# Transformer block: attention, windowed pooling and a product-key expert layer

A Trainium2 kernel in raw Bass, and a series of changes to it. Each change is traced through the code, then its result is given.

Weight tiles are numbered in one sequence and pass through a ring of four slots: SP loads `w_raw`, ACT rounds it to `w_hi` in `cut_hi`, Pool forms the remainder `w_lo` in `cut_lo`, and PE's `tile` multiplies with both halves. The counters `w_hi_done`, `w_lo_done`, `w_used` and `acc_free` order that ring by tile number. After attention, pooling and the output projection, the kernel scores product keys, keeps sixteen experts per head and token, and moves their indices and gates into `iT`, `jT` and `gT` with PE transposes. DVE then builds one-hot columns in `oh_i` and `oh_g`, PE sums them into gate matrices group by group, and ACT copies these to `stage` for storage in DRAM. The gelu activations of the first blocks are stored in DRAM too, and the closing loops multiply activations by gates and combine them with `expert_v`.

## The inputs

The reference program's inputs, by name, type and shape:

~~~text
x: float32 [1, 512, 1024]
norm_mix: float32 [1, 1024]
w_in: float32 [1, 1024, 2048]
w_pool: float32 [1, 4, 128, 128]
pool_scale: float32 [1, 512]
w_out: float32 [1, 1024, 1024]
norm_ffn: float32 [1, 1024]
w_query: float32 [1, 1024, 2048]
sub_keys: float32 [1, 8, 2, 128, 128]
expert_u: float32 [1, 16384, 1024]
expert_v: float32 [1, 16384, 1024]
norm_final: float32 [1024]
~~~

## The kernel

This version passes the check below. Parts that the changes do not touch are left out, as marked.

~~~python
from contextlib import ExitStack
import concourse.bass as bass
from concourse import mybir
ALU = mybir.AluOpType
ACT = mybir.ActivationFunctionType
AX = mybir.AxisListType
F32 = mybir.dt.float32
F32R = mybir.dt.float32r
U32 = mybir.dt.uint32
P = 128
D = 1024
T = 512
KD = D // P
TC = T // P
HEADS = 8
HD = 64
PH = 8
TOPK = 16
NEG = -1e30
EPS = 1e-6
WINDOWS = (2, 4, 8, 16)
PAD = 16
N_IN, N_OUT, N_Q = 12, 8, 16
S_OUT = N_IN
S_Q = S_OUT + N_OUT
B_PICK = 8
U_AMONG_Q = 16
U_BEHIND_Q = B_PICK * 4 - U_AMONG_Q
S_UQ = S_Q + N_Q + U_AMONG_Q
S_U = S_Q + N_Q
RING = 4
BT = 4
NBLK = P // BT
STG = 64
NSTG = T // STG
GRP = 4
SG = STG // GRP
AHEAD = 2
STORED = B_PICK + NSTG
TURNS_U = NBLK - STORED
LOOP_U = TURNS_U - 4
OUT_BANKS = 4
Y_BANK, ACC_BANK = 0, OUT_BANKS
def peer_block(nc, xT, w_qkp, w_v, w_pool, w_outq, w_uq, sub_keysT, expert_uT, expert_v, vecs, consts, outT):
    gates_dram = nc.dram_tensor("gates_dram", [NSTG, P, P * STG], F32, kind="Internal").ap()
    gelu_dram = nc.dram_tensor("gelu_dram", [STORED, P, BT * T], F32, kind="Internal").ap()
    ctx = ExitStack()
    with ctx:
        def sem(name):
            return ctx.enter_context(nc.semaphore(name))
        base = (nc.sbuf_base + 63) // 64 * 64
        top = nc.sbuf_usable_end
        arena = ctx.enter_context(nc.sbuf_tensor("arena", [P, (top - base - 64) // 4], F32))
        def at(name, shape, dt, offset):
            n = 4
            for s in shape[1:]:
                n *= s
            n = (n + 31) // 32 * 32
            assert base + offset + n <= top - 64, (name, offset + n)
            return nc.alloc_sbuf_tensor_at(name, shape, dt, offset=base + offset), offset + n
        o = 0
        x1T, o = at("x1T", [P, KD, T], F32, o)
        act_hi, o = at("act_hi", [P, KD, T], F32R, o)
        act_lo, o = at("act_lo", [P, KD, T], F32R, o)
        w_raw, o = at("w_raw", [P, RING, KD, P], F32, o)
        w_hi, o = at("w_hi", [P, RING, KD, P], F32R, o)
        v_hi2, _ = at("v_hi2", [P, BT, T], F32R, o - 4 * RING * KD * P)
        v_lo2, _ = at("v_lo2", [P, BT, T], F32R, o)
        w_lo, o = at("w_lo", [P, RING, KD, P], F32R, o)
        ident, o = at("ident", [P, P], F32, o)
        iota, o = at("iota", [P, P], F32, o)
        vec_sb, o = at("vec_sb", [P, 3 * KD + 4], F32, o)
        ones, o = at("ones", [P, P], F32, o)
        eps_sb, o = at("eps_sb", [P, 8], F32, o)
        iT, o = at("iT", [P, T], F32, o)
        jT, o = at("jT", [P, T], F32, o)
        gT, o = at("gT", [P, T], F32, o)
        pT, _ = at("pT", [P, 2, TC, T], F32, o)
        geluT, o = at("geluT", [P, AHEAD, BT, T], F32, o)
        R = o
        v_raw, o = at("v_raw", [P, 2, BT, T], F32, R)
        v_hi, o = at("v_hi", [P, BT, T], F32R, o)
        v_lo, o = at("v_lo", [P, BT, T], F32R, o)
        c_hi, o = at("c_hi", [P, 2, BT, T], F32R, o)
        c_lo, o = at("c_lo", [P, 2, BT, T], F32R, o)
        gate_in, o = at("gate_in", [P, 2, NSTG, BT, STG], F32, o)
        sq, o = at("sq", [P, KD, T], F32, R)
        std, o = at("std", [P, T], F32, o)
        var, o = at("var", [P, T], F32, o)
        rstd, o = at("rstd", [P, T], F32, o)
        tnw, o = at("tnw", [P, T], F32, o)
        rstd2, o = at("rstd2", [P, T], F32, o)
        RN = o
        qkT, o = at("qkT", [P, 8, T], F32, R)
        v_tok, o = at("v_tok", [P, TC, T], F32, RN)
# ... lines 96 to 103 left out
        RM = o
# ... lines 105 to 107 left out
        AW = 10 * P
        SLOTS = 3
        pr, o = at("pr", [P, SLOTS, AW], F32, RM)
        wpl, o = at("wpl", [P, 4, P], F32, o)
        lvl, _ = at("lvl", [P, 2, PAD + T], F32, R + 16 * 1024)
        ptmp, o = at("ptmp", [P, 4, T], F32, o)
        skT, o = at("skT", [P, 2 * PH, P], F32, RN)
        q2, o = at("q2", [P, 2, T], F32, o)
        topv, o = at("topv", [P, 2, TC, TOPK], F32, o)
        topi, o = at("topi", [P, 2, TC, TOPK], U32, o)
        tmp8, o = at("tmp8", [P, TC, P], F32, o)
        cand, o = at("cand", [P, TC, TOPK, TOPK], F32, o)
        tmpc, o = at("tmpc", [P, TC, TOPK * TOPK], F32, o)
        pos, o = at("pos", [P, TC, TOPK], U32, o)
        kk, o = at("kk", [P, 2, TC, TOPK], U32, o)
        best, o = at("best", [P, TC, PH, TOPK], F32, o)
        kf, o = at("kf", [P, 2, TC, PH, TOPK], F32, o)
        tf, o = at("tf", [P, 2, TC, PH, TOPK], F32, o)
        ij, o = at("ij", [P, 2, TC, PH, TOPK], F32, o)
        gsum, o = at("gsum", [P, TC, PH], F32, o)
        oh16, _ = at("oh16", [P, 2, PH, TOPK, TOPK], F32, R)
        stage, o = at("stage", [P, 2, P, STG], F32, R)
        oh_i, o = at("oh_i", [P, 4, GRP, P], F32, o)
        oh_g, o = at("oh_g", [P, 4, GRP, P], F32, o)
        ps = ctx.enter_context(nc.psum_tensor("ps", [P, 8, T], F32))
        x_in = [sem(f"x_in{q}") for q in range(4)]
        const_in = sem("const_in")
        w_in_sem = [sem(f"w_in{r}") for r in range(RING)]
        wv_in = [sem(f"wv_in{r}") for r in range(4)]
        pool_w_in = sem("pool_w_in")
        keys_in = sem("keys_in")
        v_in = [sem("v_in0"), sem("v_in1")]
        gate_in_sem = [sem("gate_in0"), sem("gate_in1")]
        gelu_out = [sem("gelu_out0"), sem("gelu_out1")]
        gelu_in = [sem("gelu_in0"), sem("gelu_in1")]
        stage_out = [sem("stage_out0"), sem("stage_out1")]
        out_done = sem("out_done")
        w_hi_done = sem("w_hi_done")
        w_lo_done = sem("w_lo_done")
        w_used = sem("w_used")
        acc_free = sem("acc_free")
        consts_set = sem("consts_set")
# ... lines 150 to 170 left out
        o_lo = sem("o_lo")
        sums_done = sem("sums_done")
        pooled_done = sem("pooled_done")
        pmix_done = sem("pmix_done")
        pscaled = sem("pscaled")
        pmix_hi = sem("pmix_hi")
        pmix_lo = sem("pmix_lo")
        sc_done = sem("sc_done")
        sc_used = sem("sc_used")
        cand_done = sem("cand_done")
        ohk_done = sem("ohk_done")
        ohk_mul = sem("ohk_mul")
        ij_done = sem("ij_done")
        shifted = sem("shifted")
        g_exp = sem("g_exp")
        gates_done = sem("gates_done")
        tr_done = sem("tr_done")
        tr_out = sem("tr_out")
        oh_done = sem("oh_done")
        oh_used = sem("oh_used")
        gate_out = sem("gate_out")
        v_hi_done = sem("v_hi_done")
        v_lo_done = sem("v_lo_done")
        c_mul = sem("c_mul")
        c_hi_done = sem("c_hi_done")
        c_lo_done = sem("c_lo_done")
        y_done = sem("y_done")
        y_out = sem("y_out")
        dve_self = sem("dve_self")
        final_done = sem("final_done")
        block = ctx.enter_context(nc.Block())
        S_AT = ((0, 0), (1, 0), (0, P), (2, 0))
        P_AT = (0, P, 3 * P, 6 * P)
        def w_source(s):
            if s < S_OUT:
                return w_qkp[s]
            if s < S_Q:
                return w_outq[s - S_OUT]
            if s < S_UQ:
                pair, r = divmod(s - S_Q, 4)
                return w_uq[2 * pair + r] if r < 2 else expert_uT[2 * pair + r - 2]
            return expert_uT[s - S_U]
        def last_of(block):
            return S_Q + 8 * block + 7 if block < U_AMONG_Q // BT else S_U + BT * block + BT - 1
        @block.sync
        def _(sp):
            def load_w(s, src=None, first=False):
                if not first:
                    sp.wait_ge(w_lo_done, s - RING + 1)
                slot = s % RING if isinstance(s, int) else None
                sp.dma_start(w_raw[:, slot], w_source(s)).then_inc(w_in_sem[slot], 16)
            for q in range(4):
                sp.dma_start(x1T[:, 2 * q:2 * q + 2], xT[:, 2 * q:2 * q + 2]).then_inc(x_in[q], 16)
# ... lines 224 to 226 left out
            sp.dma_start(ident[:], consts[:, 0:P]).then_inc(const_in, 16)
            sp.dma_start(iota[:], consts[:, P:2 * P]).then_inc(const_in, 16)
            sp.dma_start(cnt[:], consts[:, 2 * P:2 * P + T]).then_inc(const_in, 16)
            sp.dma_start(negm[:], consts[:, 2 * P + T:2 * P + 2 * T]).then_inc(const_in, 16)
# ... lines 231 to 245 left out
            def store_gelu(block, par, last):
                sp.wait_ge(acc_free, last + 1)
                sp.dma_start(gelu_dram[bass.ds(block, 1)].rearrange("o p n -> (o p) n"),
                             geluT[:, par].rearrange("p j t -> p (j t)")).then_inc(gelu_out[par], 16)
# ... lines 250 to 255 left out
            def load_u(n, t):
                sp.wait_ge(w_lo_done, S_U + n * BT + t - RING + 1)
                sp.dma_start(w_raw[:, t], expert_uT[bass.ds(n * BT + t, 1)].rearrange(
                    "o p k m -> (o p) k m")).then_inc(w_in_sem[t], 16)
            with sp.Fori(0, NSTG // 2) as i:
                for b in range(2):
# ... lines 262 to 264 left out
                    store_gelu(c + B_PICK, b, c * BT + (S_U + B_PICK * BT + 3))
                    sp.wait_ge(gate_out, c * SG + (SG + OUT_BANKS))
                    sp.dma_start(gates_dram[bass.ds(c, 1)].rearrange("o p n -> (o p) n"),
                                 stage[:, b].rearrange("p j t -> p (j t)")).then_inc(stage_out[b], 16)
            def load_gates(n, par):
                src = gates_dram[:, :, bass.ds(n * (BT * STG), BT * STG)].rearrange(
                    "c i (j t) -> i c (j t)", t=STG)
                sp.dma_start(gate_in[:, par].rearrange("p c j t -> p c (j t)"), src).then_inc(gate_in_sem[par], 16)
            def load_gelu(n, par):
                sp.dma_start(geluT[:, par].rearrange("p j t -> p (j t)"),
                             gelu_dram[bass.ds(n, 1)].rearrange("o p n -> (o p) n")).then_inc(gelu_in[par], 16)
            def load_v(n, half):
                src = expert_v.rearrange("(i j) d -> i j d", j=P)[:, bass.ds(n * BT, BT), half * T:(half + 1) * T]
                sp.dma_start(v_raw[:, half], src).then_inc(v_in[half], 16)
# ... lines 279 to 290 left out
            for b in range(2):
                sp.wait_ge(gelu_out[b], 16 * (STORED // 2))
            def step(q, blk, par, nxt, nxt2, loads, stored=False):
                if nxt2 is not None:
                    sp.wait_ge(c_mul, q + 1)
# ... lines 296 to 311 left out
            def block_of(q):
                return q + STORED if q < TURNS_U else q - TURNS_U
# ... lines 314 to 331 left out
        def _(pool):
            pool.memset(ones[:], 1.0).then_inc(consts_set, 1)
            pool.memset(eps_sb[:], EPS).then_inc(consts_set, 1)
            pool.memset(zp[:, :, 0:PAD], 0.0).then_inc(consts_set, 1)
            def cut_lo(s, slot, checked=True):
                if checked:
                    pool.wait_ge(w_used, s - RING + 1)
                pool.wait_ge(w_hi_done, s + 1)
                pool.tensor_tensor(w_lo[:, slot], w_raw[:, slot], w_hi[:, slot].bitcast(F32),
                                   ALU.subtract).then_inc(w_lo_done, 1)
            for s in range(S_OUT + RING):
                cut_lo(s, s % RING, s >= RING)
# ... lines 344 to 353 left out
                    if l == 0 and g:
                        pool.wait_ge(pooled_done, 3 * g)
                    dst = lvl[:, l % 2]
                    pool.tensor_tensor(dst[:, lo:PAD + T], src[:, lo:PAD + T], src[:, lo - w:PAD + T - w],
                                       ALU.add).then_inc(sums_done, 1)
                    done += 1
                    src = dst
            for h in range(HEADS):
                pool.wait_ge(rden_done, h + 1)
                for i in range(TC):
                    a = pr[:, h % SLOTS, P_AT[i]:P_AT[i] + (i + 1) * P]
                    pool.tensor_scalar(a, a, rden[:, h % SLOTS, i:i + 1], None, ALU.mult).then_inc(p_norm, 1)
            for s in range(S_OUT + RING, S_UQ + RING):
                cut_lo(s, s % RING)
            for tc in range(TC):
                pool.wait_ge(ohk_done, tc + 1)
                pool.tensor_tensor(oh16[:, 0], oh16[:, 0], tf[:, 0, tc].unsqueeze(2).broadcast_to(
                    [P, PH, TOPK, TOPK]), ALU.mult).then_inc(ohk_mul, 1)
                for t in range(U_BEHIND_Q // TC):
                    s = S_UQ + RING + U_BEHIND_Q // TC * tc + t
                    cut_lo(s, s % RING)
            with pool.Fori(B_PICK + 1, NBLK) as n:
                for t in range(BT):
                    cut_lo(n * BT + (S_U + t), t)
        @block.scalar
        def _(act):
            def cut_hi(s, slot, uses):
                act.wait_ge(w_in_sem[slot], uses * 16)
                if not (isinstance(s, int) and s < RING):
                    act.wait_ge(w_used, s - RING + 1)
                act.activation(w_hi[:, slot], w_raw[:, slot], ACT.Copy).then_inc(w_hi_done, 1)
            def square(k):
                act.activation(sq[:, k], x1T[:, k], ACT.Square).then_inc(sq_done, 1)
            def root(n):
                act.wait_ge(ssq_done, n + 1)
                act.activation(std[:], ps[:, 6], ACT.Sqrt, scale=1.0 / D, bias=eps_sb[:, 0:1]).then_inc(std_done, 1)
            def high_of_normed(n):
                for k in range(KD):
                    act.wait_ge(normed, n * KD + k + 1)
                    act.activation(act_hi[:, k], sq[:, k], ACT.Copy).then_inc(act_hi_done, 1)
            act.wait_ge(consts_set, 3)
            for k in range(KD):
# ... lines 396 to 401 left out
            for s in range(N_IN):
# ... lines 403 to 405 left out
                out = qkT[:, s] if s < 8 else zp[:, s - 8, PAD:PAD + T]
                act.activation(out, ps[:, ACC_BANK + s % 2], ACT.Copy).then_inc(acc_free, 1)
                cut_hi(s + RING, (s + RING) % RING, (s + RING) // RING + 1)
            for k in range(KD):
                act.wait_ge(wv_in[k % 4], 16 * (k // 4 + 1))
                if k >= 4:
                    act.wait_ge(wv_used, k - 3)
                act.activation(wv_hi[:, k % 4], wv_raw[:, k % 4], ACT.Copy).then_inc(wv_hi_done, 1)
            act.wait_ge(wv_used, KD)
            for tc in range(TC):
                act.activation(v_tok[:, tc], ps[:, tc], ACT.Copy).then_inc(vtok_done, 1)
            def exps(h):
                act.wait_ge(nb_done, h + 1)
                for i in range(TC):
                    a = pr[:, h % SLOTS, P_AT[i]:P_AT[i] + (i + 1) * P]
                    act.activation(a, a, ACT.Exp, scale=HD ** -0.5, bias=nb[:, h % SLOTS, i:i + 1]).then_inc(p_exp, 1)
            def transposed_out(h):
                for i in range(TC):
                    act.wait_ge(pt_done, h * TC + i + 1)
                    if i == 0 and h >= 2:
                        act.wait_ge(o_done, h - 1)
                    act.activation(pT[:, h % 2, 0:i + 1, i * P:(i + 1) * P],
                                   ps[:, (3, 6)[i % 2], 0:(i + 1) * P].rearrange("p (a b) -> p a b", b=P),
                                   ACT.Copy).then_inc(pt_out, 1)
            def head_out(h):
                act.wait_ge(o_done, h + 1)
                b = HD * (h % 2)
                act.activation(act_hi[b:b + HD, h // 2], ps[b:b + HD, 7], ACT.Copy).then_inc(o_hi, 1)
            for h in range(HEADS + 3):
                if 2 <= h < HEADS + 2:
# ... lines 436 to 440 left out
            for g in range(4):
                act.wait_ge(pscaled, g + 1)
                act.activation(act_hi[:, 4 + g], ptmp[:, g], ACT.Copy).then_inc(pmix_hi, 1)
            for s in range(S_OUT, S_Q):
                if s >= S_OUT + 2:
# ... lines 446 to 453 left out
            high_of_normed(1)
            def gelu(u, slot, s, free=None):
                act.wait_ge(w_used, s + 1)
                if free is not None:
                    act.wait_ge(gelu_out[slot], free)
                act.activation(geluT[:, slot, u], ps[:, ACC_BANK + u % 2], ACT.Gelu).then_inc(acc_free, 1)
            for s in range(S_Q, S_UQ + (B_PICK * BT - U_AMONG_Q)):
                pair, part = divmod(s - S_Q, 4)
                if s < S_UQ and part < 2:
                    hp = 2 * pair + part
                    act.wait_ge(w_used, s + 1)
                    if hp >= 2:
                        act.wait_ge(sc_done, hp - 1)
                    act.activation(q2[:, hp % 2], ps[:, ACC_BANK + s % 2], ACT.Copy).then_inc(acc_free, 1)
                else:
                    u = 2 * pair + part - 2 if s < S_UQ else s - S_U
                    blk = u // BT
                    gelu(u % BT, blk % 2, s, 16 * (blk // 2) if u % BT == 0 and blk >= 2 else None)
                cut_hi(s + RING, (s + RING) % RING, (s + RING) // RING + 1)
            act.wait_ge(shifted, 1)
            act.activation(best[:], best[:], ACT.Exp).then_inc(g_exp, 1)
            act.wait_ge(tr_done, 1)
            act.activation(iT[:], ps[:, 0], ACT.Copy).then_inc(tr_out, 1)
            act.activation(jT[:], ps[:, 1], ACT.Copy).then_inc(tr_out, 1)
            act.activation(gT[:], ps[:, 2], ACT.Copy).then_inc(tr_out, 1)
            act.wait_ge(tr_out, 3)
            act.nop().then_inc(gate_out, OUT_BANKS)
            def gate_sums_out(c, b, first):
                if not first:
                    act.wait_ge(stage_out[b], 16 * (c // 2) if isinstance(c, int) else c_half[0] * 16)
                for g in range(SG):
                    act.wait_ge(oh_used, c * SG + (g + 1))
                    act.activation(stage[:, b, :, g * GRP:(g + 1) * GRP].rearrange("p j t -> p t j"),
                                   ps[:, g % 4].rearrange("p (t j) -> p t j", j=P), ACT.Copy).then_inc(gate_out, 1)
                    if g % 4 == 3:
                        t = g // 4
                        s = c * BT + (S_U + B_PICK * BT + t)
                        half = c // 2 if isinstance(c, int) else c_half[0]
                        gelu(t, b, s, (half + B_PICK // 2) * 16 if t == 0 else None)
                        cut_hi(s + BT, t, c + (S_U // RING + B_PICK + 2))
            c_half = [None]
            gate_sums_out(0, 0, True)
            gate_sums_out(1, 1, True)
            with act.Fori(1, NSTG // 2) as i:
                c_half[0] = i
                for b in range(2):
                    gate_sums_out(i * 2 + b, b, False)
            def cut_v(n, half):
                act.wait_ge(v_in[half], (n + 1) * 16)
                act.activation(v_hi[:], v_raw[:, half], ACT.Copy).then_inc(v_hi_done, 1)
            def cut_c(n, par):
                act.wait_ge(c_mul, n + 1)
                act.activation(c_hi[:, par], geluT[:, par], ACT.Copy).then_inc(c_hi_done, 1)
            def cut_v2(q):
                act.wait_ge(v_in[1], (q + 1) * 16)
                act.activation(v_hi2[:], v_raw[:, 1], ACT.Copy).then_inc(v_hi_done, 1)
            def tiles_between(q, half, cut):
                for t in (2 * half, 2 * half + 1):
                    s = q * BT + (S_U + (STORED + AHEAD) * BT + t)
                    if t == 0:
                        act.wait_ge(c_lo_done, q + 1)
                    gelu(t, par_of[0], s)
                    if cut:
                        cut_hi(s + BT, t, q + (S_U // RING + STORED + AHEAD + 2))
# ... lines 518 to 528 left out
            def step(q, par, tiles, cut):
                par_of[0] = par
                cut_c(q + 1, 1 - par)
                act.wait_ge(y_done, q * 8 + 4)
                cut_v(q, 1)
                if tiles:
                    tiles_between(q, 0, cut)
                act.wait_ge(y_done, q * 8 + 8)
                cut_v(q + 1, 0)
                if tiles:
                    tiles_between(q, 1, cut)
# ... lines 540 to 544 left out
            def stored_step(q, par, last):
                cut_v2(q)
                if not last:
                    cut_c(q + 1, 1 - par)
                act.wait_ge(y_done, q * 8 + 4)
                if not last:
                    cut_v(q + 1, 0)
                    act.wait_ge(y_done, q * 8 + 8)
# ... lines 553 to 562 left out
        def _(pe):
            def three(out, w, sl, m, start, stop):
                (wh, wl), (mh, ml) = w, m
                pe.matmul(out, wh[sl], mh, start=start, stop=False)
                pe.matmul(out, wh[sl], ml, start=False, stop=False)
                return pe.matmul(out, wl[sl], mh, start=False, stop=stop)
            def tile(s, slot, first=False, part=range(KD), act_ready=None):
                if part[0] == 0:
                    pe.wait_ge(w_lo_done, s + 1)
                    if not first:
                        pe.wait_ge(acc_free, s - 1)
                for k in part:
                    if act_ready is not None:
                        pe.wait_ge(act_lo_done, act_ready + k + 1)
                    last = three(ps[:, ACC_BANK + slot % 2], (w_hi, w_lo), (slice(None), slot, k),
                                 (act_hi[:, k], act_lo[:, k]), k == 0, k == KD - 1)
                if part[-1] == KD - 1:
                    last.then_inc(w_used, 1)
            def sum_squares(n):
                for k in range(KD):
                    pe.wait_ge(sq_done, n * KD + k + 1)
                    last = pe.matmul(ps[:, 6], ones[:], sq[:, k], start=k == 0, stop=k == KD - 1)
                last.then_inc(ssq_done, 1)
# ... lines 586 to 599 left out
            def scores(h):
                if h:
                    pe.wait_ge(s_masked, h * TC)
                b, c = HD * (h % 2), h // 2
                for i in range(TC):
                    bank, col = S_AT[i]
                    w = (i + 1) * P
                    pe.matmul(ps[:, bank, col:col + w], qkT[b:b + HD, c, i * P:(i + 1) * P],
                              qkT[b:b + HD, 4 + c, 0:w], start=True, stop=True).then_inc(s_done, 1)
            def transposes(h):
                if h == 0:
# ... lines 611 to 621 left out
            def weighted(h):
                pe.wait_ge(pt_out, (h + 1) * TC)
                if h:
                    pe.wait_ge(o_lo, h)
                b = HD * (h % 2)
                for kb in range(TC):
                    last = pe.matmul(ps[b:b + HD, 7, kb * P:T], v_tok[:, kb, h * HD:(h + 1) * HD],
                                     pT[:, h % 2, kb, kb * P:T], start=kb == 0, stop=kb == TC - 1)
                last.then_inc(o_done, 1)
# ... lines 631 to 638 left out
            for g in range(4):
                pe.wait_ge(pooled_done, 3 * g + 3)
                pe.matmul(ps[:, g], wpl[:, g], ptmp[:, g], start=True, stop=True).then_inc(pmix_done, 1)
            pe.wait_ge(o_lo, HEADS)
            pe.wait_ge(pmix_lo, 4)
# ... lines 644 to 646 left out
            def key_scores(hp):
                if hp == 0:
                    pe.wait_ge(keys_in, 16)
                s = S_Q + 4 * (hp // 2) + hp % 2
                pe.wait_ge(acc_free, s + 1)
                if hp >= 2:
                    pe.wait_ge(sc_used, hp - 1)
                for tc in range(TC):
                    last = pe.matmul(ps[:, 6 + hp % 2, tc * P:(tc + 1) * P], q2[:, hp % 2, tc * P:(tc + 1) * P],
                                     skT[:, hp], start=True, stop=True)
                last.then_inc(sc_done, 1)
                return last
            for s in range(S_Q, S_UQ):
                tile(s, s % RING, act_ready=None if s > S_Q else KD)
                pair, part = divmod(s - S_Q, 4)
                if part in (1, 2):
                    key_scores(2 * pair + part - 1)
            for s in range(S_UQ, S_U + B_PICK * BT):
                tile(s, s % RING)
            pe.wait_ge(ij_done, 2 * TC)
            pe.wait_ge(gates_done, 1)
            for w in range(3):
                for tc in range(TC):
                    src = (ij[:, w, tc] if w < 2 else best[:, tc]).rearrange("p h k -> p (h k)")
                    last = pe.transpose(ps[:, w, tc * P:(tc + 1) * P], src, ident[:])
            last.then_inc(tr_done, 1)
            def gate_group(g, slot):
                pe.wait_ge(oh_done, g + 1)
                pe.wait_ge(gate_out, g + 1)
                for u in range(GRP):
                    last = pe.matmul(ps[:, slot, u * P:(u + 1) * P], oh_i[:, slot, u], oh_g[:, slot, u],
                                     start=True, stop=True)
                last.then_inc(oh_used, 1)
            with pe.Fori(0, NSTG) as c:
                for pair in range(SG // 2):
                    for b in range(2):
                        gate_group(c * SG + (2 * pair + b), (2 * pair + b) % 4)
                    t, half = divmod(pair, 2)
                    tile(c * BT + (S_U + B_PICK * BT + t), t, part=range(half * KD // 2, (half + 1) * KD // 2))
            for s in range(S_U + STORED * BT, S_U + (STORED + AHEAD) * BT):
                tile(s, s % RING)
            def combine(q, half, par, v):
                pe.wait_ge(v_lo_done, q * 2 + half + 1)
                if half == 0:
                    pe.wait_ge(c_lo_done, q + 1)
                for t in range(BT):
                    for m in range(OUT_BANKS):
                        if t == 0:
                            pe.wait_ge(y_out, q * 8 + (half * OUT_BANKS + m + 1))
                        last = three(ps[:, Y_BANK + m], v, (slice(None), t, slice(m * P, (m + 1) * P)),
                                     (c_hi[:, par, t], c_lo[:, par, t]), t == 0, t == BT - 1)
                        if t == BT - 1:
                            last.then_inc(y_done, 1)
            def step(q, par, tiles):
                for half in range(2):
                    combine(q, half, par, (v_hi, v_lo))
                    if tiles:
                        for t in (2 * half, 2 * half + 1):
                            tile(q * BT + (S_U + (STORED + AHEAD) * BT + t), t)
# ... lines 706 to 717 left out
        def _(dve):
            count = [0]
            def then(ins):
                count[0] += 1
                ins.then_inc(dve_self, 1)
                dve.wait_ge(dve_self, count[0])
            def norm(n):
# ... lines 725 to 731 left out
                for k in range(KD + 2):
                    if k < KD:
                        dve.scalar_tensor_tensor(
                            sq[:, k], x1T[:, k], vec_sb[:, n * KD + k:n * KD + k + 1], rstd2[:],
                            ALU.mult, ALU.mult).then_inc(normed if n < 2 else final_done, 1)
                    if k >= 2 and n < 2:
                        dve.wait_ge(act_hi_done, n * KD + k - 1)
                        dve.tensor_tensor(act_lo[:, k - 2], sq[:, k - 2], act_hi[:, k - 2].bitcast(F32),
                                          ALU.subtract).then_inc(act_lo_done, 1)
            dve.wait_ge(const_in, 6 * 16)
            norm(0)
            for k in range(KD):
# ... lines 744 to 746 left out
                dve.tensor_tensor(wv_lo[:, k % 4], wv_raw[:, k % 4], wv_hi[:, k % 4].bitcast(F32),
                                  ALU.subtract).then_inc(wv_lo_done, 1)
            dve.wait_ge(wv_used, KD)
            def mask(h):
                dve.wait_ge(s_done, (h + 1) * TC)
                if h >= SLOTS:
                    dve.wait_ge(pt_done, (h - SLOTS + 1) * TC)
                for i in range(TC):
                    bank, col = S_AT[i]
                    w = (i + 1) * P
                    dve.tensor_tensor_reduce(pr[:, h % SLOTS, P_AT[i]:P_AT[i] + w], ps[:, bank, col:col + w],
                                             negm[:, T - w:T], 1.0, -3e38, ALU.add, ALU.max,
                                             mx[:, h % SLOTS, i:i + 1]).then_inc(s_masked, 1)
                dve.wait_ge(s_masked, (h + 1) * TC)
                dve.tensor_scalar(nb[:, h % SLOTS], mx[:, h % SLOTS], -(HD ** -0.5), None, ALU.mult).then_inc(nb_done, 1)
            def weigh(h):
                for i in range(TC):
                    dve.wait_ge(p_exp, h * TC + i + 1)
                    w = (i + 1) * P
                    a = pr[:, h % SLOTS, P_AT[i]:P_AT[i] + w]
                    dve.tensor_tensor_reduce(a, a, cnt[:, T - w:T], 1.0, 0.0, ALU.mult, ALU.add,
                                             den[:, h % SLOTS, i:i + 1]).then_inc(p_cnt, 1)
                dve.wait_ge(p_cnt, (h + 1) * TC)
                dve.reciprocal(rden[:, h % SLOTS], den[:, h % SLOTS]).then_inc(rden_done, 1)
            def low_of_head(h):
                dve.wait_ge(o_hi, h + 1)
                b = HD * (h % 2)
                dve.tensor_tensor(act_lo[b:b + HD, h // 2], ps[b:b + HD, 7], act_hi[b:b + HD, h // 2].bitcast(F32),
                                  ALU.subtract).then_inc(o_lo, 1)
            def pooled(g):
                dve.wait_ge(sums_done, (g + 1) * (g + 2) // 2)
                s, z = lvl[:, g % 2, PAD:], zp[:, g, PAD:]
                dve.scalar_tensor_tensor(ptmp[:, g, PAD:], s[:, PAD:], 1.0 / WINDOWS[g], z[:, PAD:], ALU.mult,
                                         ALU.subtract).then_inc(pooled_done, 1)
                dve.tensor_tensor(ptmp[:, g, 0:PAD], s[:, 0:PAD], rcw[:, g], ALU.mult).then_inc(pooled_done, 1)
                dve.wait_ge(pooled_done, 3 * g + 2)
                dve.tensor_tensor(ptmp[:, g, 0:PAD], ptmp[:, g, 0:PAD], z[:, 0:PAD],
                                  ALU.subtract).then_inc(pooled_done, 1)
            for g in range(4):
                pooled(g)
# ... lines 787 to 793 left out
            for g in range(4):
                dve.wait_ge(pmix_done, g + 1)
                dve.tensor_scalar(ptmp[:, g], ps[:, g], vec_sb[:, 3 * KD + g:3 * KD + g + 1], None,
                                  ALU.mult).then_inc(pscaled, 1)
            for g in range(4):
                dve.wait_ge(pmix_hi, g + 1)
                dve.tensor_tensor(act_lo[:, 4 + g], ptmp[:, g], act_hi[:, 4 + g].bitcast(F32),
                                  ALU.subtract).then_inc(pmix_lo, 1)
            for m in range(N_OUT):
                dve.wait_ge(w_used, S_OUT + m + 1)
                dve.tensor_tensor(x1T[:, m], ps[:, ACC_BANK + m % 2], x1T[:, m], ALU.add).then_inc(acc_free, 1)
            norm(1)
            LOW = -3.4028235e38
# ... lines 807 to 820 left out
            for h in range(PH):
# ... lines 822 to 826 left out
                dve.tensor_tensor(
                    cand[:], topv[:, 0].unsqueeze(3).broadcast_to([P, TC, TOPK, TOPK]),
                    topv[:, 1].unsqueeze(2).broadcast_to([P, TC, TOPK, TOPK]), ALU.add).then_inc(cand_done, 1)
                dve.wait_ge(cand_done, h + 1)
                sixteen_best(TC, lambda c: best[:, c, h], lambda c: pos[:, c],
# ... lines 832 to 839 left out
            g3 = gsum[:].rearrange("p c h -> p (c h)").unsqueeze(2).broadcast_to([P, TC * PH, TOPK])
            dve.tensor_tensor(b3, b3, g3, ALU.subtract).then_inc(shifted, 1)
            def onehot16(w, tc):
                return dve.tensor_tensor(
                    oh16[:, w].rearrange("p h k m -> p (h k) m"),
                    kf[:, w, tc].rearrange("p h k -> p (h k)").unsqueeze(2).broadcast_to([P, PH * TOPK, TOPK]),
                    iota[:, 0:TOPK].unsqueeze(1).broadcast_to([P, PH * TOPK, TOPK]), ALU.is_equal)
            def pick(w, tc):
                return dve.tensor_reduce(ij[:, w, tc].rearrange("p h k -> p (h k)"),
                                         oh16[:, w].rearrange("p h k m -> p (h k) m"), AX.X, ALU.add)
            for tc in range(TC):
                onehot16(0, tc).then_inc(ohk_done, 1)
                then(onehot16(1, tc))
                then(dve.tensor_tensor(oh16[:, 1], oh16[:, 1], tf[:, 1, tc].unsqueeze(2).broadcast_to(
                    [P, PH, TOPK, TOPK]), ALU.mult))
                pick(1, tc).then_inc(ij_done, 1)
                dve.wait_ge(ohk_mul, tc + 1)
                pick(0, tc).then_inc(ij_done, 1)
                dve.wait_ge(ij_done, 2 * tc + 2)
            dve.wait_ge(g_exp, 1)
            then(dve.tensor_reduce(gsum[:].rearrange("p c h -> p (c h)"), b3, AX.X, ALU.add))
            then(dve.reciprocal(gsum[:], gsum[:]))
            dve.tensor_tensor(b3, b3, g3, ALU.mult).then_inc(gates_done, 1)
            dve.wait_ge(tr_out, 3)
            def columns(g, slot, again):
                if again:
                    dve.wait_ge(oh_used, g - 3)
                dve.tensor_tensor(oh_i[:, slot], iota[:].unsqueeze(1).broadcast_to([P, GRP, P]),
                                  iT[:, bass.ds(g * GRP, GRP)].unsqueeze(2).broadcast_to([P, GRP, P]), ALU.is_equal)
                for u in range(GRP):
                    t = bass.ds(g * GRP + u, 1)
                    last = dve.tensor_scalar(oh_g[:, slot, u], iota[:], jT[:, t], gT[:, t], ALU.is_equal, ALU.mult)
                last.then_inc(oh_done, 1)
            for g in range(4):
                columns(g, g, False)
            with dve.Fori(1, T // GRP // 4) as i:
                for slot in range(4):
                    columns(i * 4 + slot, slot, True)
            def gate_block(q, par, fill, ready):
                dve.wait_ge(*ready)
                dve.wait_ge(gate_in_sem[par], fill * 16)
                c = geluT[:, par].rearrange("p j (c t) -> p j c t", t=STG)
                dve.tensor_tensor(c, c, gate_in[:, par].rearrange("p c j t -> p j c t"),
                                  ALU.mult).then_inc(c_mul, 1)
            def made(q):
                return acc_free, q * BT + (S_U + (STORED + 1) * BT)
            def fetched(par, fill):
                return gelu_in[par], (fill - TURNS_U // 2) * 16
            def low_of_c(q, par):
                dve.wait_ge(c_hi_done, q + 1)
                dve.tensor_tensor(c_lo[:, par], geluT[:, par], c_hi[:, par].bitcast(F32),
                                  ALU.subtract).then_inc(c_lo_done, 1)
            def low_of_v(q, half, second=False):
                dve.wait_ge(v_hi_done, q * 2 + half + 1)
                lo, hi = (v_lo2, v_hi2) if second else (v_lo, v_hi)
                dve.tensor_tensor(lo[:], v_raw[:, half], hi[:].bitcast(F32), ALU.subtract).then_inc(v_lo_done, 1)
            def add_out(q, half):
                for m in range(OUT_BANKS):
                    dve.wait_ge(y_done, q * 8 + (half * OUT_BANKS + m + 1))
                    dve.tensor_tensor(x1T[:, half * OUT_BANKS + m], ps[:, Y_BANK + m],
                                      x1T[:, half * OUT_BANKS + m], ALU.add).then_inc(y_out, 1)
            dve.wait_ge(stage_out[0], 16 * (NSTG // 2))
            dve.wait_ge(gate_out, OUT_BANKS + T // GRP)
            dve.engine_nop().then_inc(y_out, OUT_BANKS)
            low_of_v(0, 0)
# ... lines 905 to 907 left out
            def step(q, par, fill, ready):
                gate_block(q + 1, 1 - par, fill, ready)
                low_of_c(q + 1, 1 - par)
                add_out(q, 0)
                low_of_v(q, 1)
                add_out(q, 1)
                low_of_v(q + 1, 0)
            def stored_step(q, par, fill):
                low_of_v(q, 1, True)
                if fill is not None:
                    gate_block(q + 1, 1 - par, fill, fetched(1 - par, fill))
                add_out(q, 0)
                if fill is not None:
                    low_of_c(q + 1, 1 - par)
                    low_of_v(q + 1, 0)
                add_out(q, 1)
# ... lines 924 to 936 left out
def kernel(x, norm_mix, w_in, w_pool, pool_scale, w_out, norm_ffn, w_query, sub_keys, expert_u, expert_v, norm_final):
# ... lines 938 to 951 left out
    consts = f(np.concatenate([
        np.eye(P, dtype=np.float32), np.tile(np.arange(P, dtype=np.float32), (P, 1)), hold,
        np.where(hold > 0, 0.0, NEG).astype(np.float32), np.tile(rc, (P, 1))], axis=1))
# ... lines 955 to 968 left out
    aps = [nc.dram_tensor(n, a.shape, F32, kind="ExternalInput").ap() for n, a in arrays.items()]
    out = nc.dram_tensor("outT", (P, KD, T), F32, kind="ExternalOutput").ap()
# ... lines 971 to 975 left out
~~~

## The check

Each version is built for the chip and then run in the instruction-level simulator with its race detector on. The run must end, and the outputs must be finite and agree with the reference within bounds. A version can fail by a data race (a PSUM bank conflict among them), a semaphore race, a deadlock, NaN or inf, wrong values, a read of memory that it has not written, or a refusal by the build. The simulator fills memory that was never written with NaN and refuses most reads of bytes that still belong to an earlier tile.

## Change 1, to the kernel above

~~~diff
--- before.py
+++ after.py
@@ -36,6 +36,7 @@
 GRP = 4
 SG = STG // GRP
 AHEAD = 2
+B_PICK = 6
 STORED = B_PICK + NSTG
 TURNS_U = NBLK - STORED
 LOOP_U = TURNS_U - 4
~~~

The change rebinds `B_PICK` to 6 below the line that computes `U_BEHIND_Q` from 8, so only the later uses see 6. Two things are to be checked: whether the tiles `cut_lo` takes in Pool's `ohk_done` loop are ones `cut_hi` has supplied by then and end where `pool.Fori(B_PICK + 1, NBLK)` begins, and whether the `gelu_out` counts match the stores with `B_PICK` at 6.

With `S_UQ` at 52 and `RING` at 4, Pool has cut tiles 0 to 55 before the `ohk_done` loop. `U_BEHIND_Q` is still 16, so that loop takes four tiles per `tc`, 56 to 71. ACT's loop now ends at `s` = 59, which makes 63 its last `cut_hi`, and PE's `range(S_UQ, S_U + B_PICK * BT)` ends at tile 59, which leaves `w_used` at 60. `pool.Fori(B_PICK + 1, NBLK)` begins at tile 64, so 64 to 71 are also numbered twice.

The `gelu_out` counts follow the new value. Block 6 + `c` waits for `(half + B_PICK // 2) * 16`, and its slot has held `half` + 3 earlier blocks.

The overrun is met first. At `tc` = 2 Pool makes the third `ohk_mul` product and enters `cut_lo(64)`, which waits for `w_used` 61. Tile 60 lies in PE's `Fori`, behind `pe.wait_ge(ij_done, 2 * TC)`. DVE has brought `ij_done` to 7; the eighth is `pick(0, 3)`, which waits for `ohk_mul` 4. That product stands behind `cut_lo(64)` on Pool, so the circle is closed.

Verdict: it deadlocks.

Result: the version deadlocked.

~~~text
DeadlockException: Deadlock detected!
simulate(): machine quiescent with 9 timeline(s) still parked — deadlock:
  Core 0: PE waits for DVE, DVE waits for PL, PL waits for PE.
  The program has branches, so an instruction said to be still to come may never run.
  Core 0: PE is stuck at I-4300 (EventSemaphore, just before kernel.py:672): ij_done (Sem164) is 7 and must be >= 8. DVE I-6799 (TensorReduce, kernel.py:849) would add 1, but DVE is stuck at it.
  Core 0: DVE is stuck at I-6799 (TensorReduce, kernel.py:849): ohk_mul (Sem163) is 3 and must be >= 4. PL I-1016 (TensorTensor, kernel.py:371) would add 1, but comes 8 instructions after I-1004, where PL is stuck.
[cut]
~~~

## Change 2, to the kernel above

~~~diff
--- before.py
+++ after.py
@@ -369,8 +369,8 @@
                 pool.wait_ge(ohk_done, tc + 1)
                 pool.tensor_tensor(oh16[:, 0], oh16[:, 0], tf[:, 0, tc].unsqueeze(2).broadcast_to(
                     [P, PH, TOPK, TOPK]), ALU.mult).then_inc(ohk_mul, 1)
-                for t in range(U_BEHIND_Q // TC):
-                    s = S_UQ + RING + U_BEHIND_Q // TC * tc + t
+                for t in range(2):
+                    s = S_UQ + RING + 2 * tc + t
                     cut_lo(s, s % RING)
             with pool.Fori(B_PICK + 1, NBLK) as n:
                 for t in range(BT):
~~~

The change makes Pool cut two tiles after each `ohk_mul` product, where it cut `U_BEHIND_Q // TC`, and numbers them to suit. Two things are to be checked: whether `w_lo_done` reaches every count that the PE's `tile` waits for before its transposes, and whether the last `s` of that loop is followed directly by the first `s` of `pool.Fori(B_PICK + 1, NBLK)`.

Pool's earlier loops run `cut_lo` for tiles 0 to 55. The edited loop numbers its tiles 56 + 2 * `tc` + `t`, which gives 56 to 63, so `w_lo_done` stands at 64 when it ends. PE's `range(S_UQ, S_U + B_PICK * BT)` runs from 52 to 67 before the transposes, and `tile(64)` to `tile(67)` wait for `w_lo_done` 65 to 68. Four of the counts needed there are not supplied by this loop.

`pool.Fori(B_PICK + 1, NBLK)` starts at `n` = 9, whose first tile is 9 * 4 + 36 = 72. `cut_lo` takes tiles 64 to 71 nowhere. `cut_lo(72)` first waits for `w_used` 69, while PE has finished tiles 0 to 63 and `w_used` is 64.

PE therefore waits in `tile(64)` for a 65th `w_lo_done`, and Pool's next increment waits for five more tiles from PE. ACT's `gelu` for tile 64 waits for `w_used` 65, ahead of the `ACT.Exp` on `best`, so `g_exp` stays 0 and DVE, its picks finished, stops at `dve.wait_ge(g_exp, 1)`.

Verdict: it deadlocks.

Result: the version deadlocked.

~~~text
DeadlockException: Deadlock detected!
simulate(): machine quiescent with 17 timeline(s) still parked — deadlock:
  core 0 I-1036: parked on SemWait { wait: SyncWait { sync_type: semaphore, id: 128, ant_name: Some("w_used"), wait_mode: sem_ge_reg, wait_value: None, wait_reg: Some("Pool_tmp_1032") }, receive_overhead_ns: 8 }
  core 0 I-1626: parked on SemWait { wait: SyncWait { sync_type: semaphore, id: 128, ant_name: Some("w_used"), wait_mode: sem_ge_imm, wait_value: Some(65), wait_reg: None }, receive_overhead_ns: 4 }
  core 0 I-289: parked on SemWait { wait: SyncWait { sync_type: semaphore, id: 127, ant_name: Some("w_lo_done"), wait_mode: sem_ge_imm, wait_value: Some(65), wait_reg: None }, receive_overhead_ns: 0 }
[cut]
~~~

## Change 3, to the kernel above

~~~diff
--- before.py
+++ after.py
@@ -36,6 +36,7 @@
 GRP = 4
 SG = STG // GRP
 AHEAD = 2
+B_PICK = 6
 STORED = B_PICK + NSTG
 TURNS_U = NBLK - STORED
 LOOP_U = TURNS_U - 4
@@ -74,7 +75,8 @@
         eps_sb, o = at("eps_sb", [P, 8], F32, o)
         iT, o = at("iT", [P, T], F32, o)
         jT, o = at("jT", [P, T], F32, o)
-        gT, o = at("gT", [P, T], F32, o)
+        g_hi, o = at("g_hi", [P, T], F32R, o)
+        g_lo, o = at("g_lo", [P, T], F32, o)
         pT, _ = at("pT", [P, 2, TC, T], F32, o)
         geluT, o = at("geluT", [P, AHEAD, BT, T], F32, o)
         R = o
@@ -127,8 +129,9 @@
         gsum, o = at("gsum", [P, TC, PH], F32, o)
         oh16, _ = at("oh16", [P, 2, PH, TOPK, TOPK], F32, R)
         stage, o = at("stage", [P, 2, P, STG], F32, R)
-        oh_i, o = at("oh_i", [P, 4, GRP, P], F32, o)
-        oh_g, o = at("oh_g", [P, 4, GRP, P], F32, o)
+        oh_i, o = at("oh_i", [P, 2, GRP, P], F32R, o)
+        oh_gh, o = at("oh_gh", [P, 2, GRP, P], F32R, o)
+        oh_gl, o = at("oh_gl", [P, 2, GRP, P], F32R, o)
         ps = ctx.enter_context(nc.psum_tensor("ps", [P, 8, T], F32))
         x_in = [sem(f"x_in{q}") for q in range(4)]
         const_in = sem("const_in")
@@ -186,6 +189,7 @@
         gates_done = sem("gates_done")
         tr_done = sem("tr_done")
         tr_out = sem("tr_out")
+        glo_done = sem("glo_done")
         oh_done = sem("oh_done")
         oh_used = sem("oh_used")
         gate_out = sem("gate_out")
@@ -369,8 +373,8 @@
                 pool.wait_ge(ohk_done, tc + 1)
                 pool.tensor_tensor(oh16[:, 0], oh16[:, 0], tf[:, 0, tc].unsqueeze(2).broadcast_to(
                     [P, PH, TOPK, TOPK]), ALU.mult).then_inc(ohk_mul, 1)
-                for t in range(U_BEHIND_Q // TC):
-                    s = S_UQ + RING + U_BEHIND_Q // TC * tc + t
+                for t in range(2):
+                    s = S_UQ + RING + 2 * tc + t
                     cut_lo(s, s % RING)
             with pool.Fori(B_PICK + 1, NBLK) as n:
                 for t in range(BT):
@@ -475,8 +479,8 @@
             act.wait_ge(tr_done, 1)
             act.activation(iT[:], ps[:, 0], ACT.Copy).then_inc(tr_out, 1)
             act.activation(jT[:], ps[:, 1], ACT.Copy).then_inc(tr_out, 1)
-            act.activation(gT[:], ps[:, 2], ACT.Copy).then_inc(tr_out, 1)
-            act.wait_ge(tr_out, 3)
+            act.activation(g_hi[:], ps[:, 2], ACT.Copy).then_inc(tr_out, 1)
+            act.wait_ge(glo_done, 1)
             act.nop().then_inc(gate_out, OUT_BANKS)
             def gate_sums_out(c, b, first):
                 if not first:
@@ -670,17 +674,18 @@
                     src = (ij[:, w, tc] if w < 2 else best[:, tc]).rearrange("p h k -> p (h k)")
                     last = pe.transpose(ps[:, w, tc * P:(tc + 1) * P], src, ident[:])
             last.then_inc(tr_done, 1)
-            def gate_group(g, slot):
+            def gate_group(g, b, bank):
                 pe.wait_ge(oh_done, g + 1)
                 pe.wait_ge(gate_out, g + 1)
                 for u in range(GRP):
-                    last = pe.matmul(ps[:, slot, u * P:(u + 1) * P], oh_i[:, slot, u], oh_g[:, slot, u],
-                                     start=True, stop=True)
+                    out = ps[:, bank, u * P:(u + 1) * P]
+                    pe.matmul(out, oh_i[:, b, u], oh_gh[:, b, u], start=True, stop=False)
+                    last = pe.matmul(out, oh_i[:, b, u], oh_gl[:, b, u], start=False, stop=True)
                 last.then_inc(oh_used, 1)
             with pe.Fori(0, NSTG) as c:
                 for pair in range(SG // 2):
                     for b in range(2):
-                        gate_group(c * SG + (2 * pair + b), (2 * pair + b) % 4)
+                        gate_group(c * SG + (2 * pair + b), b, (2 * pair + b) % 4)
                     t, half = divmod(pair, 2)
                     tile(c * BT + (S_U + B_PICK * BT + t), t, part=range(half * KD // 2, (half + 1) * KD // 2))
             for s in range(S_U + STORED * BT, S_U + (STORED + AHEAD) * BT):
@@ -861,20 +866,23 @@
             then(dve.reciprocal(gsum[:], gsum[:]))
             dve.tensor_tensor(b3, b3, g3, ALU.mult).then_inc(gates_done, 1)
             dve.wait_ge(tr_out, 3)
-            def columns(g, slot, again):
+            dve.tensor_tensor(g_lo[:], ps[:, 2], g_hi[:].bitcast(F32), ALU.subtract).then_inc(glo_done, 1)
+            dve.wait_ge(glo_done, 1)
+            def columns(g, b, again):
                 if again:
-                    dve.wait_ge(oh_used, g - 3)
-                dve.tensor_tensor(oh_i[:, slot], iota[:].unsqueeze(1).broadcast_to([P, GRP, P]),
-                                  iT[:, bass.ds(g * GRP, GRP)].unsqueeze(2).broadcast_to([P, GRP, P]), ALU.is_equal)
+                    dve.wait_ge(oh_used, g - 1)
                 for u in range(GRP):
                     t = bass.ds(g * GRP + u, 1)
-                    last = dve.tensor_scalar(oh_g[:, slot, u], iota[:], jT[:, t], gT[:, t], ALU.is_equal, ALU.mult)
+                    dve.tensor_scalar(oh_i[:, b, u], iota[:], iT[:, t], None, ALU.is_equal)
+                    dve.tensor_scalar(oh_gh[:, b, u], iota[:], jT[:, t], g_hi[:, t].bitcast(F32), ALU.is_equal,
+                                      ALU.mult)
+                    last = dve.tensor_scalar(oh_gl[:, b, u], iota[:], jT[:, t], g_lo[:, t], ALU.is_equal, ALU.mult)
                 last.then_inc(oh_done, 1)
-            for g in range(4):
-                columns(g, g, False)
-            with dve.Fori(1, T // GRP // 4) as i:
-                for slot in range(4):
-                    columns(i * 4 + slot, slot, True)
+            for b in range(2):
+                columns(b, b, False)
+            with dve.Fori(1, T // GRP // 2) as i:
+                for b in range(2):
+                    columns(i * 2 + b, b, True)
             def gate_block(q, par, fill, ready):
                 dve.wait_ge(*ready)
                 dve.wait_ge(gate_in_sem[par], fill * 16)
~~~

The change sets `B_PICK` to 6, cuts two tiles per `tc` on Pool, and forms the gate sums from F32R one-hots with the gate split into `g_hi` and `g_lo`, in two slots. Two things are to be checked: whether `oh_used` at `g - 1` protects each slot of `oh_i`, `oh_gh` and `oh_gl`, and whether Pool's `cut_lo` numbering stays gapless and matched to `cut_hi`.

Group `g` uses slot `b` = `g` % 2 on both engines, and DVE's two first groups plus `Fori(1, 64)` make the 128 groups that PE reads. `oh_used` rises on the last of a group's eight matmuls, and the Trainium skill's TensorE page states that matmuls complete in program order. The slot's earlier user is group `g` - 2, and a count of `g` - 1 means that groups 0 to `g` - 2 are finished. Each high and low matmul pair ends before the next `start=True` in its bank. DVE reads bank 2 for `g_lo` after `tr_out` 3, and ACT opens `gate_out` only after `glo_done`, so PE overwrites nothing early.

Pool's loop now takes tiles 56 to 63. ACT's loop ends at 59 with `cut_hi` of 63, and PE's tiles up to 59 bring `w_used` to 60, the most that `cut_lo(63)` needs. `Fori(7, 32)` starts at 64, where `gate_sums_out` starts too: `s` = 60, `cut_hi` of 64, `uses` 17. `cut_lo(64)` waits for tile 60, whose halves are ready. The numbering has no gap and no repeat.

Verdict: it passes the check.

Result: the version passed the check.
